# A change to a kernel

A Trainium2 kernel in raw Bass. Each change is traced through the code before it is run; then its result is given, and at the end why.

## The inputs

From the reference program:

~~~python
D_MODEL = 1024
BATCH = 1
SEQ = 512
DEPTH = 1
HEAD_DIM = 64
N_FOX_HEADS = 8
N_SB_HEADS = 8
FOX_WIDTH = N_FOX_HEADS * HEAD_DIM
SB_WIDTH = N_SB_HEADS * HEAD_DIM
MIX_WIDTH = FOX_WIDTH + SB_WIDTH
IN_COLS = 3 * FOX_WIDTH + 3 * SB_WIDTH + N_FOX_HEADS
Q_BLOCK = 128
N_MEM = 256
N_MEM_HEADS = 4
MEM_HEAD_DIM = D_MODEL // N_MEM_HEADS
D_FF = ((8 * D_MODEL // 3 + 255) // 256) * 256
CONV_WIDTH = 3
EPS = 1e-6
DEPTH_2 = 2
CHUNK = 64
N_A = DEPTH_2 // 2
N_B = DEPTH_2 - N_A
GMLP_BLOCK = 128
GATE_DIM = 2 * D_MODEL
A_GROUPS = 8
A_GROUP_DIM = GATE_DIM // A_GROUPS
B_HEADS = 8
QK_NOPE = 128
QK_ROPE = 64
V_HEAD = 128
Q_LORA = 384
KV_LORA = 256
ROPE_THETA = 10000.0
D_FF_2 = 4 * D_MODEL
_drawn_inputs = setup_inputs
def setup_inputs(seed=0):
    out = dict(first_inputs(seed))
    for name, value in second_inputs(seed + 1).items():
        if name != "x":
            out[name + "_2"] = value
    return out
def setup_inputs(seed=0):
    import zlib
    import numpy as np
    out = dict(_drawn_inputs(seed))
    spreads = {}
    factors = {'fox_out_g': 4.748,
     'sb_out_g': 4.637,
     'xattn_norm_g': 8.0,
     'mem_norm_g': 8.0,
     'ffn_norm_g': 4.35,
     'conv_b': 4.477,
     'a_ln_v_g_2': 4.817,
     'a_ln_v_b_2': 8.0,
     'b_q_norm_g_2': 8.0,
     'kv_src_norm_g_2': 4.44,
     'kv_a_norm_g_2': 3.653}
    for name, (base, spread) in spreads.items():
        noise = np.random.default_rng([zlib.crc32(name.encode()), seed]).standard_normal(out[name].shape)
        drawn = base * np.exp(spread * noise) if base else spread * noise
        out[name] = __import__('jax').numpy.asarray(drawn.astype(out[name].dtype))
    for name, factor in factors.items():
        out[name] = (out[name] * factor).astype(out[name].dtype)
    return out
~~~

## The kernel

This version passes the check below. Parts that the changes do not touch are left out, as marked.

~~~python
from contextlib import ExitStack
import numpy as np
import concourse.bass as bass
from concourse import mybir
F32 = mybir.dt.float32
F32R = mybir.dt.float32r
I32 = mybir.dt.int32
ALU = mybir.AluOpType
ACT = mybir.ActivationFunctionType
AX = mybir.AxisListType
P = 128
S = 512
D = 1024
KT = D // P
TT = S // P
NMEM = 256
MT = NMEM // P
HEADS = 8
HD = 64
# ... lines 20 to 24 left out
NOPE, ROPE, VH = 128, 64, 128
# ... lines 26 to 31 left out
PIECES = 2
# ... lines 33 to 46 left out
class Count:
    def __init__(self):
        self.n = 0
def weight_stream(w):
    def columns(name, first, n=COLS, tiles=2):
# ... lines 52 to 55 left out
    def rows(name, granule):
        v = w[name].rearrange("(k p) n -> p k n", p=P)
        def parts(raw):
            return [(raw.rearrange("p (k n) -> p k n", k=2), v[:, 2 * granule:2 * granule + 2, :])]
        return SLOT, KT, parts, 0
    def quarter(name, granule, half, tiles=4):
        v = w[name].rearrange("(k p) n -> p k n", p=P)
        def parts(raw):
            return [(raw.rearrange("p (k n) -> p k n", k=4), v[:, 4 * granule:4 * granule + 4, 512 * half:512 * half + 512])]
        return SLOT, tiles, parts, 0
    def tokens(name, block):
        return [quarter(name, 0, block, tiles=1), quarter(name, 1, block, tiles=3)]
# ... lines 68 to 72 left out
    def q_heads(pair):
        v = w["b_w_q_b_2"].rearrange("(k p) n -> p k n", p=P)
        def parts(raw):
            d = raw[:, 0:3 * 512].rearrange("p (k n) -> p k n", n=512)
            out = []
            for j in range(2):
                at = (2 * pair + j) * (NOPE + ROPE)
# ... lines 80 to 85 left out
        v = w["kv_w_b_2"].rearrange("(k p) n -> p k n", p=P)
        return SLOT, 8, lambda raw: [(raw.rearrange("p (k n) -> p k n", k=2), v[:, :, 1024 * c:1024 * c + 1024])], 0
    def mlp(up, down):
        u = lambda g: columns(up, COLS * g)
# ... lines 90 to 101 stand in the diff
        out += [g(2 * n + 1), v(2 * n + 1), g(2 * n + 2), v(2 * n + 2)] + down("w_down", n)
    out += [rows("w_down", 10)]
    gate_u = [columns("a_w_in_2", COLS * c) for c in range(8)]
    for n in range(4):
        out += [("tiles", 2)] * (n == 3) + tokens("a_w_in_2", GATE // 512 + n)
    out += [("tiles", 2)]
    out += gate_u[0:7] + [("tiles", 4)] + gate_u[7:8]
    for n in range(4):
        first, second = down("a_w_out_2", n)
        out += [first, ("tiles", 4 if n < 3 else 0), second]
    not_shared = sum(item[0] != "tiles" for item in out)
# ... lines 113 to 119 left out
def build(nc, w, out):
# ... lines 121 to 123 left out
    with ExitStack() as ctx:
        def sb(name, shape, dt=F32):
            return ctx.enter_context(nc.sbuf_tensor(name, shape, dt))
        def sem(name):
            return ctx.enter_context(nc.semaphore(name))
# ... lines 129 to 132 left out
        h_hi = sb("h_hi", [P, KT, S], F32R)
        h_lo = sb("h_lo", [P, KT, S], F32R)
        g_hi = sb("g_hi", [P, 4, S], F32R)
        g_lo = sb("g_lo", [P, 4, S], F32R)
        vec = sb("vec", [P, NVEC])
        ident = sb("ident", [P, P])
        ones = sb("ones", [P, P])
        causal = sb("causal", [P, P])
# ... lines 141 to 148 stand in the diff
        arena = sb("arena", [P, 21504])
        def at(start, *shape):
            n = int(np.prod(shape))
            v = arena[:, start:start + n]
            if len(shape) == 2:
                return v.rearrange("p (a b) -> p a b", b=shape[1])
            return v
        x_stage, mem_stage = at(0, TT, D), at(14336, MT, D)
        vec_stage = at(12288, 3, P)
# ... lines 158 to 173 stand in the diff
        lat_q, lat_kv, lat_sq = at(0, 3, S), at(1536, 2, S), at(4096, 5, S)
        mla_q, mla_k, mla_v, mla_qr = at(0, 8, S), at(4096, 8, S), at(8192, TT, 1024), at(12288, 8, S)
        rope_k, rope_t = at(18432, S), at(18944, S)
        ang, turns, pos_i = at(20480, S), at(20992, S), at(6656, S)
        rope_a, rope_b = at(20480, S), at(20992, S)
        y_final, out_stage = at(4096, KT, S), at(8192, TT, D)
        OUT_PIECES = [(half, t) for half in range(2) for t in range(TT)]
        neg_max, row_sum, row_inv = small[:, 0:2], small[:, 2:4], small[:, 4:6]
        eps_t, invf, phase = small[:, 6:7], small[:, 7:8], small[:, 8:9]
        one_col, b_forget = small[:, 9:10], small[:, 10:11]
# ... lines 184 to 187 left out
        bank = [ctx.enter_context(nc.psum_tensor(f"bank{i}", [P, S], F32)) for i in range(8)]
        tile_bank, s_bank, pt_bank, o_bank = bank[0:4], bank[4:6], bank[6], bank[7]
        col_bank, stat_bank = pt_bank, o_bank
# ... lines 191 to 201 left out
        tile_full = sem("tile_full")
        tile_taken = sem("tile_taken")
        vec_t = sem("vec_t")
        hi_done = sem("hi_done")
        h_ready = sem("h_ready")
# ... lines 207 to 212 left out
        act_own = sem("act_own")
        act_out = sem("act_out")
        t_made = sem("t_made")
        s_full = sem("s_full")
        s_masked = sem("s_masked")
        s_taken = sem("s_taken")
        p_ready = sem("p_ready")
        pt_full = sem("pt_full")
        pt_taken = sem("pt_taken")
# ... lines 222 to 227 stand in the diff
        out_vector = sem("out_vector")
        out_scalar = sem("out_scalar")
        stored = sem("stored")
# ... lines 231 to 234 left out
        def quarter_view(t, slot):
            return t[:, slot, :].rearrange("p (k n) -> p k n", k=4)
        def gain(name, i=0):
            c = COLUMN[name] + i
            return vec[:, c:c + 1]
        def out_banks(tiles):
# ... lines 241 to 253 stand in the diff
        passed, loads = 0, [0, 0]
        stream, NOT_SHARED = weight_stream(w)
        for item in stream:
            passed += item[1]
            if item[0] != "tiles":
# ... lines 259 to 267 left out
        def split_piece(c, j):
            size, _, _, used = CHUNKS[c]
            at = slice(j * size // PIECES, (j + 1) * size // PIECES)
# ... lines 271 to 276 left out
        def _(sp):
            x_cols = x_in.rearrange("(t p) n -> p t n", p=P)
            for c, (_, _, parts, _) in enumerate(CHUNKS):
# ... lines 280 to 289 left out
                for dst, src in parts(raw[:, c % 2, :]):
                    sp.dma_start(dst, src).then_inc(w_loaded[c % 2], 16)
            for k in range(4):
                half, t = OUT_PIECES[2 * k]
# ... lines 294 to 300 left out
        def _(pool):
            def in_turn(n, ins):
                ins.then_inc(consts, 1)
                pool.wait_ge(consts, n)
            G = nc.gpsimd
# ... lines 306 to 315 left out
            in_turn(11, G.memset(chunked[0:64, 64:128], MASKED))
            in_turn(12, G.affine_select(out=ident[:], in_=ident[:], compare_op=ALU.not_equal, fill=1.0, base=0,
                                        pattern=[[-1, P]], channel_multiplier=1))
            in_turn(13, G.affine_select(out=causal[:], in_=causal[:], compare_op=ALU.is_ge, fill=MASKED, base=0,
# ... lines 320 to 325 stand in the diff
                G.tensor_tensor(lo, src, hi.bitcast(F32), ALU.subtract).then_inc(w_split_pool, 1)
        @block.tensor
        def _(pe):
            chunk, tile, h_n, g_n, stats = Count(), Count(), Count(), Count(), Count()
            unit, group = Count(), Count()
            def wait_chunk():
                pe.wait_ge(w_split, by_vector(chunk.n + 1))
                if SHARED[chunk.n]:
                    pe.wait_ge(w_split_pool, by_pool(chunk.n + 1))
            def next_bank():
                if tile.n >= 4:
                    pe.wait_ge(tile_taken, tile.n - 3)
                return tile_bank[tile.n % 4]
            def full(last):
                last.then_inc(tile_full, 1)
                tile.n += 1
            def split_sum(dst, stationary, moving, arrive=None, part=None):
                n = len(stationary)
                for k in part or range(n):
                    (a_hi, a_lo), (b_hi, b_lo) = stationary[k], moving[k]
                    if arrive is not None:
                        pe.wait_ge(h_ready, arrive + k + 1)
# ... lines 348 to 351 left out
            def h_tiles(n=KT, first=0, cut=slice(0, S)):
                return [(h_hi[:, first + k, cut], h_lo[:, first + k, cut]) for k in range(n)]
# ... lines 354 to 356 left out
            def w_tiles(n, cut, view=cols_view):
                slot = chunk.n % 2
                return [(view(w_hi, slot)[:, k, cut], view(w_lo, slot)[:, k, cut]) for k in range(n)]
            def by_feature(tiles=2, moving=None, arrive=None, n_tokens=S):
                wait_chunk()
                for j in range(tiles):
                    dst = next_bank()[:, 0:n_tokens]
                    full(split_sum(dst, w_tiles(KT, slice(P * j, P * j + P)), moving or h_tiles(),
                                   arrive if j == 0 else None))
                chunk.n += 1
# ... lines 367 to 424 left out
            def stat(acc, tokens=S, by_col=False, bank=stat_bank, col_at=0):
                pe.wait_ge(acc_ready, stats.n + 1)
                if group.n:
                    pe.wait_ge(o_taken, group.n)
# ... lines 429 to 445 left out
            def attention(kind, units, scores, values, n_after=lambda s: None, v_tiles=0):
                n = len(units)
                per = GROUP[kind]
                first, first_group = unit.n, group.n
                pe.wait_ge(tile_taken, tile.n - v_tiles)
                v_end = tile.n
                for s in range(n + 3):
                    if s < n:
                        u = first + s
                        if u >= 2:
                            pe.wait_ge(s_taken, u - 1)
                        h, i = units[s]
                        scores(h, i, s_bank[u % 2][:, 0:keys(kind, i)]).then_inc(s_full, 1)
                    if 0 <= s - 3 < n:
# ... lines 460 to 462 left out
                        if s == 3:
                            pe.wait_ge(tile_taken, v_end)
                        if (s - 3) % per == 0:
                            pe.wait_ge(o_taken, first_group + (s - 3) // per)
                        values(h, i, prob_t[:, u % 2, :]).then_inc(pv_done, 1)
                        if (s - 3) % per == per - 1:
                            group.n += 1
# ... lines 470 to 476 stand in the diff
                            last = nc.tensor.transpose(pt_bank[:, P * k:P * k + P],
                                                       prob[:, u % 2, P * k:P * k + P], ident[:])
                        last.then_inc(pt_full, 1)
                    n_after(s)
                unit.n += n
            def several(ops):
                for j, (dst, a, b, first, last) in enumerate(ops):
                    ins = nc.tensor.matmul(dst, a, b, start=first, stop=last)
                return ins
            pe.wait_ge(consts, CONSTANTS)
            pe.wait_ge(vec_loaded, 16)
            for g, rows in enumerate(VECTORS):
                n = sum(r for _, r in rows)
# ... lines 490 to 527 stand in the diff
            by_feature()
            turn(mem_stage, MT, NMEM, [mem_loaded])
            by_feature(1)
            by_feature()
            by_feature()
            stat(sq_mem[:, 0, :], NMEM, by_col=True)
# ... lines 534 to 561 stand in the diff
            for c in range(3):
                by_feature()
            def mem_scores(h, i, dst):
                return several([(dst, mem_q[:, 2 * h + k, P * i:P * i + P], mem_k[:, 2 * h + k, :], k == 0, k == 1)
# ... lines 566 to 709 left out
        def _(dve):
# ... lines 711 to 713 left out
            def keep_order(ins):
                ins.then_inc(own, 1)
                mine.n += 1
            def settle():
                dve.wait_ge(own, mine.n)
            low_n = Count()
            def split_low(pieces=PIECES):
                for _ in range(pieces):
                    if low_n.n < PIECES * len(CHUNKS):
                        c, j = low_n.n // PIECES, low_n.n % PIECES
                        low_n.n += 1
                        if j == 0 or not SHARED[c]:
                            hi, lo, src = split_piece(c, j)
                            dve.wait_ge(w_hi_done, PIECES * c + j + 1)
                            V.tensor_tensor(lo, src, hi.bitcast(F32), ALU.subtract).then_inc(w_split, 1)
            def take(fn):
                dve.wait_ge(tile_full, tile.n + 1)
                b = tile_bank[tile.n % 4]
                fn(b).then_inc(tile_taken, 1)
                tile.n += 1
            def low_half(lo, hi, src, scale, ready):
                dve.wait_ge(hi_done, hi_n.n + 1)
                hi_n.n += 1
                if scale is None:
                    V.tensor_tensor(lo, src, hi.bitcast(F32), ALU.subtract).then_inc(ready, 1)
                else:
                    V.scalar_tensor_tensor(lo, src, scale, hi.bitcast(F32), ALU.mult, ALU.subtract).then_inc(ready, 1)
# ... lines 741 to 743 left out
            def lo_g(granule, j, src):
                p = 2 * (granule % 2) + j
                low_half(g_lo[:, p, :], g_hi[:, p, :], src, None, g_ready)
                g_n.n += 1
# ... lines 748 to 762 left out
            def finish_rstd(row, col=None):
                stats.n += 1
                dve.wait_ge(std_done, stats.n)
                ins = V.reciprocal(row, row)
                if col is not None:
                    keep_order(ins)
                    ins = V.reciprocal(col, col)
                keep_order(ins)
                settle()
            def back_tile(n):
                take(lambda b: V.tensor_tensor(x[:, n, :], b[:], x[:, n, :], ALU.add))
            def back(last=None):
                for n in range(KT):
                    back_tile(n)
                    if last and n >= 1:
                        lo_h(n - 1, last)
                if last:
                    lo_h(KT - 1, last)
            def down(last=None, then=lambda: None):
                for n in range(KT):
                    back_tile(n)
                    if last and n >= 1:
                        lo_h(n - 1, last)
                    if n == 3:
                        split_low()
                if last:
                    lo_h(KT - 1, last)
                    return
                then()
                split_low()
            def scaled(dst, by, factor=None):
                def fn(b):
                    if factor is None:
                        return V.tensor_tensor(dst, b[:], by, ALU.mult)
                    return V.scalar_tensor_tensor(dst, b[:], factor, by, ALU.mult, ALU.mult)
                return fn
            def attention(kind, units, mask, out_group, between):
                n, per = len(units), GROUP[kind]
                first = unit.n
                for s in range(n + 4):
                    if 0 <= s - 2 < n:
# ... lines 804 to 812 stand in the diff
                            settle()
                            V.tensor_tensor(prob[:, u % 2, 0:nk], prob[:, u % 2, 0:nk],
                                            stick[:, S - nk + 1:S + 1], ALU.mult).then_inc(p_ready, 1)
                        else:
                            keep_order(V.reciprocal(row_inv[:, u % 2:u % 2 + 1], row_sum[:, u % 2:u % 2 + 1]))
                            settle()
                            V.tensor_scalar(prob[:, u % 2, 0:nk], prob[:, u % 2, 0:nk],
                                            row_inv[:, u % 2:u % 2 + 1], None, ALU.mult).then_inc(p_ready, 1)
                    between(s)
                    if s < n:
# ... lines 823 to 826 left out
                        dve.wait_ge(s_full, u + 1)
                        if mask is not None:
                            ins = V.tensor_tensor(b[:, nk - P:nk], b[:, nk - P:nk], mask[:], ALU.add)
# ... lines 830 to 832 left out
                        if kind != "sb":
                            ins = V.tensor_reduce(neg_max[:, u % 2:u % 2 + 1], b[:, 0:nk], AX.X, ALU.max, negate=True)
                        ins.then_inc(s_masked, 1)
                    if 0 <= s - 3 < n and (s - 3) % per == per - 1:
                        dve.wait_ge(pv_done, first + s - 3 + 1)
# ... lines 838 to 843 left out
            split_low()
            for n in range(KT):
                take(lambda b: V.tensor_copy(x[:, n, :], b[:]))
# ... lines 847 to 855 stand in the diff
                take(lambda b: V.tensor_tensor(mem_k[:, n, :], b[:, 0:NMEM], rstd[:, 1, 0:NMEM], ALU.mult))
            def mem_values_of(c):
                def two_tokens(b):
                    for t in range(MT):
                        last = V.tensor_scalar(mem_v[:, t, COLS * c:COLS * c + COLS], b[:, COLS * t:COLS * t + COLS],
# ... lines 861 to 880 stand in the diff
                for t in range(TT):
                    take(lambda b: V.tensor_scalar(fox_v[:, t, :], b[:], rstd_col[:, t:t + 1], None, ALU.mult))
# ... lines 883 to 892 stand in the diff
            dve.wait_ge(tile_taken, tile.n)
            dve.wait_ge(f_loaded, 16)
            V.tensor_scalar(f_z[0:8, :], f_z[0:8, :], b_forget[0:8], None, ALU.add).then_inc(t_made, 1)
# ... lines 896 to 901 left out
            acts.n += 1
            dve.wait_ge(act_out, acts.n)
            keep_order(V.tensor_scalar(f_z[0:8, :], f_z[0:8, :], 0.0, None, ALU.min))
# ... lines 905 to 978 stand in the diff
            for n in range(KT):
                take(scaled(mem_q[:, n, :], rstd[:, 0, :], 256 ** -0.5))
                if n in (1, 3, 5):
                    split_low()
            def mem_group(g, b):
                lows_done()
                V.tensor_copy(t_buf[:, :, 256 * (g % 2):256 * (g % 2) + 256],
                              b[:].rearrange("p (j n) -> p j n", j=2)).then_inc(o_taken, 1)
# ... lines 987 to 1011 left out
            def gated(pair):
                def w_col(name, j):
                    return gain(name, 2 * pair + (j % 2) + 22 * (j // 2))
                for j in range(4):
                    acts.n += 1
                    dve.wait_ge(act_out, acts.n)
# ... lines 1018 to 1311 left out
        def _(act):
# ... lines 1313 to 1330 left out
            def beside(steps):
                return lambda s: split_high(1) if s + 1 in steps else None
# ... lines 1333 to 1335 left out
            def squares(s, n, src):
                A(s[:, n, :], src, ACT.Square).then_inc(sq_done, 1)
            def high_half(dst, src, scale=1.0):
                A(dst, src, ACT.Copy, scale=scale).then_inc(hi_done, 1)
                hi_n.n += 1
# ... lines 1341 to 1348 left out
            def root(row, col, row_src, col_src, width):
                stats.n += 1
                act.wait_ge(stat_full, stats.n)
                if row is not None:
                    ins = A(row, row_src, ACT.Sqrt, scale=1.0 / width, bias=eps_t)
                if col is not None:
                    ins = A(col, col_src, ACT.Sqrt, scale=1.0 / width, bias=eps_t)
                ins.then_inc(std_done, 1)
            def back(last=False, name=None):
                if not last:
                    tile.n += KT
                    split_high()
                    return
                for n in range(KT):
                    taken()
                    prep(n, name)
                split_high()
            def down(last=False, name=None, then=lambda: None):
# ... lines 1367 to 1374 left out
                act.wait_ge(tile_full, tile.n)
                then()
                split_high()
            def hi_g(granule, from_t=True):
                for j in range(2):
                    if from_t:
                        made.n += 1
                        act.wait_ge(t_made, made.n)
                    high_half(g_hi[:, 2 * (granule % 2) + j, :], t_buf[:, j, :])
            def attention(kind, units, n_after=lambda s: None, n_group=lambda g: None):
                n, per = len(units), GROUP[kind]
                first = unit.n
                for s in range(n + 4):
                    if 0 <= s - 2 < n:
# ... lines 1389 to 1394 left out
                        A(prob_t[:, u % 2, 0:nk], pt_bank[:, 0:nk], ACT.Copy).then_inc(pt_taken, 1)
                    if s < n:
# ... lines 1397 to 1401 left out
                            act.wait_ge(pt_full, u - 1)
                        src, dst = s_bank[u % 2][:, 0:nk], prob[:, u % 2, 0:nk]
                        if kind == "sb":
# ... lines 1405 to 1412 stand in the diff
                unit.n += n
            m_hi = g_hi[:].rearrange("p a b -> p (a b)").rearrange("p (k n) -> p k n", n=NMEM)
            split_high()
# ... lines 1416 to 1431 left out
            act.wait_ge(t_made, made.n)
            A(f_a[0:8, :], f_z[0:8, :], ACT.Abs).then_inc(act_own, 1)
            act.wait_ge(act_own, 1)
            A(f_a[0:8, :], f_a[0:8, :], ACT.Exp, scale=-1.0).then_inc(act_own, 1)
            act.wait_ge(act_own, 2)
            A(f_a[0:8, :], f_a[0:8, :], ACT.Ln, bias=one_col[0:8]).then_inc(act_out, 1)
            acts.n += 1
            tile.n += 4 + 4
            split_high()
# ... lines 1441 to 1483 stand in the diff
            tile.n += 8
            start_tile, start_group = tile.n, 8
            def mem_split(g):
                if g % 2:
                    act.wait_ge(o_taken, start_group + g + 1)
                    if g // 2 >= 2:
                        act.wait_ge(tile_full, start_tile + 8 * (g // 2 - 1))
# ... lines 1491 to 1496 left out
            def up(granule):
                for j in range(4):
# ... lines 1499 to 1502 left out
                    A(conv_y[:, j, :], conv_u[:, j, 2:], ACT.Identity, scale=gain("conv_w2", c),
                      bias=gain("conv_b", c)).then_inc(act_out, 1)
                    acts.n += 1
                made.n += 4
                for j in range(2):
                    act.wait_ge(t_made, made.n - 3 + j)
                    A(conv_s[:, j, :], conv_y[:, j, :], ACT.Silu).then_inc(act_out, 1)
# ... lines 1510 to 1522 left out
            for n in range(KT):
                A(sq_normed[:, n, :], x[:, n, :], ACT.Square, scale=gain("final_norm_g", n)).then_inc(sq_done, 1)
# ... lines 1525 to 1656 left out
    rows = dict(a)
# ... lines 1658 to 1677 left out
~~~

## The check

Each version is built for the chip and then run in the instruction-level simulator with its race detector on. The run must end, and the outputs must be finite and agree with the reference within bounds. A version can fail by a data race, a semaphore race, a deadlock, NaN or inf, wrong values, a read of memory that it has not written, or a refusal by the build. The simulator fills memory that was never written with NaN and refuses most reads of bytes that still belong to an earlier tile.

## Change 1, to the kernel above

~~~diff
--- before.py
+++ after.py
@@ -90,12 +90,12 @@
         return [x for n in range(8) for x in (u(2 * n), u(2 * n + 1), quarter(down, n, 0), quarter(down, n, 1))]
     g = lambda n: columns("w_up", COLS * n)
     v = lambda n: columns("w_up", D_FF + COLS * n)
-    down = lambda name, n: [quarter(name, n, half) for half in range(2)]
     w_in = lambda kind, n=2: [columns("w_in", HEADS * HD * kind + COLS * c) for c in range(n)]
     mkv = lambda *cs: [columns("w_mkv", COLS * c, tiles=2 if c < 4 else 1) for c in cs]
+    down = lambda name, n: [quarter(name, n, half) for half in range(2)]
     out = [("tiles", KT)] + w_in(0) + [("tiles", KT), columns("w_in", 6 * HEADS * HD, n=HEADS, tiles=1)]
-    out += w_in(1) + tokens("w_in", 2) + mkv(0, 1, 2, 3) + w_in(3) + w_in(4) + tokens("w_in", 5) + mkv(4, 5, 6)
-    out += [rows("w_out", c) for c in range(2)] + mkv(7) + [rows("w_out", c) for c in range(2, 4)]
+    out += w_in(1) + tokens("w_in", 2) + mkv(0, 1, 2, 3) + w_in(3) + w_in(4) + tokens("w_in", 5)
+    out += [("tiles", 4)] + mkv(4, 5, 6, 7) + down("w_out", 0) + [("tiles", 4)] + down("w_out", 1)
     out += [columns("w_mq", COLS * c) for c in range(4)] + [rows("w_mo", c) for c in range(4)]
     out += [g(0), v(0)]
     for n in range(5):
@@ -141,8 +141,6 @@
         strict = sb("strict", [P, P])
         chunked = sb("chunked", [P, P])
         rstd = sb("rstd", [P, 2, S])
-        neg_c = sb("neg_c", [P, S], F32R)
-        pick = sb("pick", [P, HEADS], F32R)
         rstd_col = sb("rstd_col", [P, 12])
         small = sb("small", [P, 48])
         biases = sb("biases", [P, 2, P])
@@ -158,16 +156,17 @@
         mem_t = at(19456, KT, NMEM)
         sq_mem, sq_x = at(16384, KT, NMEM), at(8192, KT, S)
         sq, sq_normed = at(0, KT, S), at(4096, KT, S)
-        sq_fox = at(18432, 4, S)
-        fox_q, fox_k, fox_v, mix_o = at(0, 8, S), at(4096, 4, S), at(6144, TT, S), at(8192, KT, S)
-        sq_sb = mix_o[:, 0:4, :]
+        fox_q, fox_k, fox_v = at(0, 8, S), at(4096, 8, S), at(8192, TT, S)
+        sb_k, mixed = at(4096, 4, S), at(10240, TT, S)
+        squared, row_stats = at(19456, S), at(19968, 80)
         mem_k, mem_v = at(12288, KT, NMEM), at(14336, MT, D)
         mem_q = at(0, KT, S)
         prob, prob_t, keep = at(16384, 2, S), at(17408, 2, S), at(18432, 2, S)
         t_buf, r_buf, t_four = at(19456, 2, S), at(20480, 2, S), at(19456, 4, S)
         stick = at(20480, S + 1)
         f_z, f_a = at(12800, S), at(13312, S)
-        rstd_fox, rstd_kv = at(19456, S), at(17408, S)
+        rstd_kv = at(17408, S)
+        row_sums, row_invs, mix_ss, mix_rs = row_stats[:, 0:32], row_stats[:, 32:64], row_stats[:, 64:68], row_stats[:, 68:72]
         conv_u, conv_y, conv_s = at(4096, 4, S + 2), at(6656, 4, S), at(8704, 2, S)
         gm_v, gm_u = at(0, TT, GATE), at(8192, 16, S)
         bs_all, ws_t, ws_sum, ws_stage = at(16384, 8, P), at(17408, 8, P), at(18432, 8, P), at(8192, 8, P)
@@ -222,6 +221,8 @@
         pv_done = sem("pv_done")
         o_taken = sem("o_taken")
         c_ready = sem("c_ready")
+        c_loaded = sem("c_loaded")
+        q_filled = sem("q_filled")
         gm_ready = sem("gm_ready")
         y_ready = sem("y_ready")
         out_full = sem("out_full")
@@ -241,13 +242,15 @@
             four = [tile_bank[(tiles + q) % 4] for q in range(4)]
             return four + [s_bank[0], s_bank[1], o_bank, four[0]]
         UNITS = [(h, i) for h in range(8) for i in range(TT)]
-        BACK_STEPS = range(15, 35, 2)
+        BLOCKS = [(h, i) for i in range(TT) for h in range(HEADS)]
+        FOX_FILL = [2] * 8 + [1] * 16 + [0] * 12
+        MIX_STEPS = range(31, 35)
         MEM_UNITS = [(h, i) for h in range(MEM_HEADS) for i in range(TT)]
-        FOX_PIECES, SB_PIECES = (4, 6, 13, 15, 21, 23, 29, 31), (4, 5, 8, 9, 12, 13, 17, 19, 31, 32)
+        FOX_PIECES, SB_PIECES = (5, 6, 9, 10, 18, 20, 26, 28), (1, 2, 7, 8, 11, 12, 16, 18, 21, 23)
         MEM_PIECES, MLA_PIECES = (2, 3, 13, 14, 17, 18), (5, 6, 21, 22, 29, 30)
         GATED_HI = [g_hi[:, 0:4, :], h_hi[:, 0:4, :], h_hi[:, 4:8, :], g_hi[:, 0:4, :]]
         GATED_LO = [g_lo[:, 0:4, :], h_lo[:, 0:4, :], h_lo[:, 4:8, :], g_lo[:, 0:4, :]]
-        GROUP = {"fox": 2 * TT, "sb": 2 * TT, "mem": 2, "mla": TT}
+        GROUP = {"fox": HEADS, "sb": HEADS, "mem": 2, "mla": TT}
         def keys(kind, i):
             return NMEM if kind == "mem" else P * (i + 1)
         CHUNKS, ENDS, LOADS = [], [], []
@@ -320,6 +323,15 @@
                                         pattern=[[-1, P]], channel_multiplier=1))
             in_turn(CONSTANTS, G.affine_select(out=strict[:], in_=strict[:], compare_op=ALU.is_gt, fill=MASKED, base=0,
                                                pattern=[[-1, P]], channel_multiplier=1))
+            pool.wait_ge(tile_full, KT)
+            G.memset(fox_q[HD:HD + 1, :, :], 1.0).then_inc(q_filled, 1)
+            pool.wait_ge(c_ready, 1)
+            for h in range(HEADS):
+                pool.dma_start(fox_k[HD:HD + 1, h, :], f_z[h:h + 1, :]).then_inc(c_loaded, 16)
+            pool.wait_ge(s_full, len(BLOCKS))
+            of_pair = fox_q.rearrange("p (a j) n -> p j a n", j=2)
+            G.memset(of_pair[HD:P, 0, :, :], 0.0).then_inc(q_filled, 1)
+            G.memset(of_pair[0:HD, 1, :, :], 0.0).then_inc(q_filled, 1)
             for c in range(NOT_SHARED, len(CHUNKS)):
                 hi, lo, src = split_piece(c, 1)
                 pool.wait_ge(w_hi_done, PIECES * c + 2)
@@ -470,7 +482,10 @@
                     if 0 <= s - 2 < n:
                         u = first + s - 2
                         h, i = units[s - 2]
-                        pe.wait_ge(p_ready, u + 1)
+                        if kind == "fox":
+                            pe.wait_ge(s_taken, u + 1)
+                        else:
+                            pe.wait_ge(p_ready, u + 1 - len(BLOCKS))
                         if u >= 1:
                             pe.wait_ge(pt_taken, u)
                         for k in range(keys(kind, i) // P):
@@ -490,38 +505,39 @@
                 last = nc.tensor.transpose(s_bank[0][:, P * g:P * g + n], vec_stage[0:n, g, :], ident[0:n, 0:n])
             last.then_inc(vec_t, 1)
             turn(x_stage, TT, S, x_loaded)
-            def mem_keys(s):
-                j, quarter = s % 8 // 4, s % 4
-                if s % 8 == 0:
+            def mem_keys(piece):
+                j, quarter = piece % 8 // 4, piece % 4
+                if piece % 8 == 0:
                     wait_chunk()
                 dst = next_bank()[:, 0:NMEM] if quarter == 0 else tile_bank[tile.n % 4][:, 0:NMEM]
                 last = split_sum(dst, w_tiles(KT, slice(P * j, P * j + P)), mem_tiles(),
                                  part=range(2 * quarter, 2 * quarter + 2))
                 if quarter == 3:
                     full(last)
-                if s % 8 == 7:
+                if piece % 8 == 7:
                     chunk.n += 1
-            def mem_values_of(s):
-                t, half = s % 4 // 2, s % 2
-                if s % 4 == 0:
+            def mem_values_of(piece):
+                t, half = piece % 4 // 2, piece % 2
+                if piece % 4 == 0:
                     wait_chunk()
-                b = next_bank() if s % 4 == 0 else tile_bank[tile.n % 4]
+                b = next_bank() if piece % 4 == 0 else tile_bank[tile.n % 4]
                 last = split_sum(b[:, COLS * t:COLS * t + COLS], mem_tiles(slice(P * t, P * t + P)),
                                  w_tiles(KT, slice(0, COLS)), part=range(4 * half, 4 * half + 4))
-                if s % 4 == 3:
+                if piece % 4 == 3:
                     full(last)
                     chunk.n += 1
+            def turn_mixed(n):
+                b = next_bank()
+                for t in range(TT):
+                    last = nc.tensor.transpose(b[:, P * t:P * t + P], mixed[:, t, P * n:P * n + P], ident[:])
+                full(last)
             def fox_scores(h, i, dst):
-                q = fox_q[:, h, P * i:P * i + P]
-                n = P * (i + 1)
-                return several([(dst, q, fox_k[:, h // 2, 0:n], True, False),
-                                (dst, pick[:, h:h + 1].to_broadcast([P, P]), neg_c[:, 0:n], False, True)])
+                return several([(dst, fox_q[0:HD + 1, h, P * i:P * i + P], fox_k[0:HD + 1, h, 0:P * (i + 1)], True, True)])
             def sb_scores(h, i, dst):
-                return several([(dst, fox_q[:, h, P * i:P * i + P], fox_k[:, h // 2, 0:P * (i + 1)], True, True)])
+                return several([(dst, fox_q[:, h, P * i:P * i + P], sb_k[:, h // 2, 0:P * (i + 1)], True, True)])
             def head_values(h, i, pt):
-                r = HD * (h % 2)
-                return several([(o_bank[r:r + HD, P * i:P * i + P], fox_v[:, k, HD * h:HD * h + HD],
-                                 pt[:, P * k:P * k + P], k == 0, k == i) for k in range(i + 1)])
+                return several([(o_bank[:, HD * h:HD * h + HD], pt[:, P * k:P * k + P],
+                                 fox_v[:, k, HD * h:HD * h + HD], k == 0, k == i) for k in range(i + 1)])
             by_feature(arrive=h_n.n)
             h_n.n += KT
             stat(sq_x[:, 0, :], by_col=True)
@@ -534,28 +550,61 @@
             by_token()
             pe.wait_ge(h_ready, h_n.n + KT)
             h_n.n += KT
-            pe.wait_ge(c_ready, 1)
-            attention("fox", UNITS, fox_scores, head_values, lambda s: mem_keys(s - 3) if s >= 3 else None,
-                      v_tiles=4)
-            by_feature()
-            stat(sq_fox[:, 0, :])
-            for c in range(3):
+            pe.wait_ge(c_loaded, 16 * HEADS)
+            pe.wait_ge(q_filled, 1)
+            piece = Count()
+            def beside_fox(s):
+                for _ in range(FOX_FILL[s]):
+                    mem_keys(piece.n)
+                    piece.n += 1
+            attention("fox", BLOCKS, fox_scores, head_values, beside_fox, v_tiles=4)
+            for c in range(4):
                 by_feature()
             by_token()
+            pe.wait_ge(q_filled, 3)
             def beside_sb(s):
-                if 3 <= s < 15:
-                    mem_values_of(s - 3)
-                elif s in BACK_STEPS:
-                    n = BACK_STEPS.index(s)
-                    back(n // KT, [n % KT], in_h=True)
-            attention("sb", UNITS, sb_scores, head_values, beside_sb, v_tiles=4)
-            back(1, range(2, 6), in_h=True)
-            stat(sq_sb[:, 0, :])
-            back(1, range(6, KT), in_h=True)
-            for piece in range(4):
-                mem_values_of(piece)
-            back(2, in_h=True)
-            back(3)
+                if s < 4:
+                    if s == 0:
+                        pe.wait_ge(t_made, 2)
+                    turn_mixed(s)
+                if 2 <= s < 18:
+                    mem_values_of(s - 2)
+                if s in MIX_STEPS:
+                    of_fox(0, [s - MIX_STEPS[0]])
+            def of_fox(half, tiles):
+                if tiles[0] == 0:
+                    wait_chunk()
+                    pe.wait_ge(tile_taken, fox_end)
+                for n in tiles:
+                    dst = next_bank()
+                    full(split_sum(dst[:], w_tiles(4, slice(P * n, P * n + P), quarter_view), h_tiles(4)))
+                if tiles[-1] == 3:
+                    chunk.n += 1
+            fox_end = tile.n + 4
+            attention("sb", BLOCKS, sb_scores, head_values, beside_sb, v_tiles=4)
+            of_fox(1, range(4))
+            pe.wait_ge(t_made, 3)
+            for n in range(4):
+                turn_mixed(n)
+            sb_end = tile.n
+            moving = [(g_hi[:, k, :], g_lo[:, k, :]) for k in range(4)]
+            wait_chunk()
+            first = tile.n
+            for k in range(4):
+                pe.wait_ge(tile_taken, sb_end - 3 + k)
+                for n in range(4):
+                    if k == 0:
+                        pe.wait_ge(tile_taken, first + n - 3)
+                    last = split_sum(tile_bank[(first + n) % 4][:], w_tiles(4, slice(P * n, P * n + P), quarter_view),
+                                     moving, part=range(k, k + 1))
+                    if k == 3:
+                        full(last)
+            chunk.n += 1
+            wait_chunk()
+            for n in range(4):
+                dst = next_bank()
+                full(split_sum(dst[:], w_tiles(4, slice(P * n, P * n + P), quarter_view), moving))
+            chunk.n += 1
             by_feature(arrive=h_n.n)
             h_n.n += KT
             stat(sq[:, 0, :])
@@ -804,9 +853,13 @@
                         u = first + s - 2
                         h, i = units[s - 2]
                         nk = keys(kind, i)
-                        dve.wait_ge(s_taken, u + 1)
-                        if kind == "sb":
-                            dve.wait_ge(p_ready, u)
+                        if kind != "fox":
+                            dve.wait_ge(s_taken, u + 1)
+                        if kind == "fox":
+                            pass
+                        elif kind == "sb":
+                            if u > len(BLOCKS):
+                                dve.wait_ge(p_ready, u - len(BLOCKS))
                             k_rev = keep[:, u % 2, 0:nk][:, ::-1]
                             keep_order(V.tensor_tensor_scan(stick[:, S - nk:S][:, ::-1], k_rev, k_rev, 1.0,
                                                             ALU.mult, ALU.min))
@@ -847,9 +900,6 @@
                 if n:
                     lo_h(n - 1, "attn_norm_g")
             lo_h(KT - 1, "attn_norm_g")
-            V.tensor_tensor(pick[:], ident[:, 0:HEADS], ident[:, 32:32 + HEADS], ALU.add)
-            for t in range(TT):
-                keep_order(V.tensor_scalar(neg_c[:, P * t:P * t + P], ident[:], 0.0, None, ALU.mult))
             sum_squares(sq_x, KT)
             split_low()
             def mem_keys(n):
@@ -861,20 +911,30 @@
                                                rstd_col[:, 4 + t:5 + t], None, ALU.mult)
                     return last
                 take(two_tokens)
-            def head_queries(each_chunk=lambda: None):
+            def head_queries(rows, each_chunk=lambda: None):
                 for n in range(4):
                     def two_heads(b):
                         for j in range(2):
                             r = slice(HD * j, HD * j + HD)
-                            last = V.scalar_tensor_tensor(fox_q[r, 2 * n + j, :], b[r, :], HD ** -0.5, rstd[r, 0, :],
-                                                          ALU.mult, ALU.mult)
+                            last = V.scalar_tensor_tensor(fox_q[rows(r), 2 * n + j, :], b[r, :], HD ** -0.5,
+                                                          rstd[r, 0, :], ALU.mult, ALU.mult)
                         return last
                     take(two_heads)
                     if n % 2:
                         each_chunk()
-            def head_keys(each_chunk):
+            def fox_keys(each_chunk):
                 for n in range(4):
-                    take(scaled(fox_k[:, n, :], rstd[:, 0, :]))
+                    def two_heads(b):
+                        for j in range(2):
+                            r = slice(HD * j, HD * j + HD)
+                            last = V.tensor_tensor(fox_k[0:HD, 2 * n + j, :], b[r, :], rstd[r, 0, :], ALU.mult)
+                        return last
+                    take(two_heads)
+                    if n % 2:
+                        each_chunk(n // 2)
+            def sb_keys(each_chunk):
+                for n in range(4):
+                    take(scaled(sb_k[:, n, :], rstd[:, 0, :]))
                     if n % 2:
                         each_chunk(n // 2)
             def head_values():
@@ -883,10 +943,7 @@
                     if t == 0:
                         split_low()
             finish_rstd(rstd[:, 0, :], rstd_col[:, 0:4])
-            for n in range(8):
-                r = slice(HD, P) if n % 2 == 0 else slice(0, HD)
-                V.memset(fox_q[r, n, :], 0.0)
-            head_queries(lambda: split_low())
+            head_queries(lambda r: slice(0, HD), lambda: split_low())
             for n in range(KT):
                 take(lambda b: V.tensor_copy(mem_t[:, n, :], b[:, 0:NMEM]))
             take(lambda b: V.tensor_tensor(f_z[0:8, :], b[0:8, :], rstd[0:8, 0, :], ALU.mult))
@@ -905,74 +962,73 @@
             settle()
             keep_order(V.tensor_tensor(f_a[0:8, :], f_a[0:8, :], f_z[0:8, :], ALU.subtract))
             settle()
-            keep_order(V.tensor_tensor_scan(f_z[0:8, :], one_col[0:8].to_broadcast([8, S]), f_a[0:8, :], 0.0,
-                                            ALU.mult, ALU.add))
-            settle()
-            keep_order(V.tensor_scalar(neg_c[0:8, :], f_z[0:8, :], 1.0, None, ALU.mult))
-            settle()
-            V.tensor_tensor(neg_c[32:40, :], f_z[0:8, :], neg_c[0:8, :].bitcast(F32), ALU.subtract).then_inc(c_ready, 1)
-            head_keys(lambda c: split_low() if c == 0 else None)
+            V.tensor_tensor_scan(f_z[0:8, :], one_col[0:8].to_broadcast([8, S]), f_a[0:8, :], 0.0,
+                                 ALU.mult, ALU.add).then_inc(c_ready, 1)
+            fox_keys(lambda c: split_low() if c == 0 else None)
             finish_rstd(rstd[:, 1, 0:NMEM], rstd_col[:, 4:6])
             split_low()
             head_values()
-            def out_to(first_tile):
+            def mixed_group(kind):
                 def fn(g, b):
-                    V.tensor_copy(mix_o[:, first_tile + g, :], b[:]).then_inc(o_taken, 1)
+                    if kind == "sb":
+                        V.tensor_copy(mixed[:, g, :], b[:]).then_inc(o_taken, 1)
+                        return
+                    inv = row_invs[:, HEADS * g:HEADS * g + HEADS]
+                    keep_order(V.reciprocal(inv, row_sums[:, HEADS * g:HEADS * g + HEADS]))
+                    settle()
+                    V.tensor_tensor(mixed[:, g, :].rearrange("p (h n) -> p h n", n=HD),
+                                    b[:].rearrange("p (h n) -> p h n", n=HD),
+                                    inv.rearrange("p (h a) -> p h a", a=1).to_broadcast([P, HEADS, HD]),
+                                    ALU.mult).then_inc(o_taken, 1)
                 return fn
-            def normed(n):
-                name, row, i = ("fox_out_g", rstd_fox, n) if n < 4 else ("sb_out_g", rstd[:, 1, :], n - 4)
-                V.scalar_tensor_tensor(mix_o[:, n, :], mix_o[:, n, :], gain(name, i), row,
-                                       ALU.mult, ALU.mult).then_inc(t_made, 1)
+            def normed():
+                acts.n += 1
+                dve.wait_ge(act_out, acts.n)
+                keep_order(V.reciprocal(mix_rs, mix_rs))
+                settle()
+                for t in range(TT):
+                    ins = V.tensor_scalar(mixed[:, t, :], mixed[:, t, :], mix_rs[:, t:t + 1], None, ALU.mult)
+                ins.then_inc(t_made, 1)
                 made.n += 1
+            def take_mixed(hi, lo, name, n):
+                dve.wait_ge(hi_done, hi_n.n + 1)
+                hi_n.n += 1
+                take(lambda b: V.scalar_tensor_tensor(lo[:, n, :], b[:], gain(name, n), hi[:, n, :].bitcast(F32),
+                                                      ALU.mult, ALU.subtract))
+            keys_ready = [s for s in range(len(BLOCKS)) for _ in range(FOX_FILL[s])]
             def beside_fox(s):
-                if s >= 7 and s % 4 == 3:
-                    mem_keys((s - 7) // 4)
+                for n in range(KT):
+                    if s == keys_ready[4 * n + 3] + 1:
+                        mem_keys(n)
                 if s in FOX_PIECES:
                     split_low(1)
-            attention("fox", UNITS, causal, out_to(0), beside_fox)
-            sum_squares(sq_fox, 4)
-            split_low()
-            head_queries(lambda: split_low())
-            head_keys(lambda c: split_low() if c == 0 else None)
-            finish_rstd(rstd_fox)
+            attention("fox", BLOCKS, causal, mixed_group("fox"), beside_fox)
+            split_low()
+            normed()
+            head_queries(lambda r: r, lambda: split_low())
+            sb_keys(lambda c: split_low() if c == 0 else None)
             split_low()
             head_values()
             keep_order(V.memset(stick[:, S:S + 1], 1.0))
             settle()
             def beside_sb(s):
-                if s < 4:
-                    normed(s)
-                elif 6 <= s < 10:
-                    n = s - 6
-                    low_half(h_lo[:, n, :], h_hi[:, n, :], mix_o[:, n, :], None, h_ready)
-                if s in (7, 11, 15):
-                    mem_values_of((s - 7) // 4)
-                elif s - 1 in BACK_STEPS:
-                    back_tile(BACK_STEPS.index(s - 1) % KT)
+                if 1 <= s < 5:
+                    take_mixed(h_hi, h_lo, "fox_out_g", s - 1)
+                if s in (6, 10, 14, 18):
+                    mem_values_of((s - 6) // 4)
+                elif s - 1 in MIX_STEPS:
+                    back_tile(s - 1 - MIX_STEPS[0])
                 if s in SB_PIECES:
                     split_low(1)
-            attention("sb", UNITS, strict, out_to(4), beside_sb)
-            def low_of_mix(n):
-                low_half(h_lo[:, n, :], h_hi[:, n, :], mix_o[:, n, :], None, h_ready)
-            sum_squares(sq_sb, 4)
-            for n in range(2, 6):
+            attention("sb", BLOCKS, strict, mixed_group("sb"), beside_sb)
+            normed()
+            split_low()
+            for n in range(4, 8):
                 back_tile(n)
-            finish_rstd(rstd[:, 1, :])
-            normed(4)
-            normed(5)
-            back_tile(6)
-            back_tile(7)
-            split_low()
-            for n in (6, 7):
-                normed(n)
-                low_of_mix(n - 2)
-            mem_values_of(3)
-            lo_g(3, 0, mix_o[:, 6, :])
-            lo_g(3, 1, mix_o[:, 7, :])
-            split_low()
-            back()
-            split_low()
-            back("xattn_norm_g")
+            for n in range(4):
+                take_mixed(g_hi, g_lo, "sb_out_g", n)
+            split_low()
+            down("xattn_norm_g")
             sum_squares(sq, KT)
             split_low()
             finish_rstd(rstd[:, 0, :])
@@ -1405,8 +1461,8 @@
                             A(dst, src, ACT.Sigmoid)
                             A(keep[:, u % 2, 0:nk], src, ACT.Sigmoid, scale=-1.0).then_inc(s_taken, 1)
                         else:
-                            A(dst, src, ACT.Exp, bias=neg_max[:, u % 2:u % 2 + 1],
-                              accum_out=row_sum[:, u % 2:u % 2 + 1]).then_inc(s_taken, 1)
+                            total = row_sums[:, u:u + 1] if kind == "fox" else row_sum[:, u % 2:u % 2 + 1]
+                            A(dst, src, ACT.Exp, bias=neg_max[:, u % 2:u % 2 + 1], accum_out=total).then_inc(s_taken, 1)
                     if 0 <= s - 3 < n and (s - 3) % per == per - 1:
                         n_group((s - 3) // per)
                     n_after(s)
@@ -1441,43 +1497,45 @@
             root(rstd[:, 1, 0:NMEM], rstd_col[:, 4:6], stat_bank[:, 0:NMEM], col_bank[:, 0:2], D)
             split_high()
             split_high()
-            def squares_of_group(s, first_tile):
-                def fn(g):
-                    act.wait_ge(o_taken, first_tile + g + 1)
-                    if first_tile:
-                        act.wait_ge(h_ready, 2 * KT + g + 1)
-                    squares(s, g, mix_o[:, first_tile + g, :])
+            def squares_of_group(first_group, steps):
+                def fn(s):
+                    if s >= 11 and (s - 4) % HEADS == HEADS - 1:
+                        g = (s - 4) // HEADS
+                        act.wait_ge(o_taken, first_group + g + 1)
+                        A(squared, mixed[:, g, :], ACT.Square, accum_out=mix_ss[:, g:g + 1]).then_inc(act_own, 1)
+                    if s + 1 in steps:
+                        split_high(1)
                 return fn
-            def fox_halves(s):
-                if 4 <= s < 8:
-                    made.n += 1
-                    act.wait_ge(t_made, made.n)
-                    high_half(h_hi[:, s - 4, :], mix_o[:, s - 4, :])
-                if s + 1 in SB_PIECES:
-                    split_high(1)
-            attention("fox", UNITS, beside(FOX_PIECES), squares_of_group(sq_fox, 0))
+            def mixed_root(n):
+                act.wait_ge(act_own, n)
+                A(mix_rs, mix_ss, ACT.Sqrt, scale=1.0 / 512, bias=eps_t).then_inc(act_out, 1)
+                acts.n += 1
+            def high_of_mixed(hi, name, n):
+                act.wait_ge(tile_full, tile.n + 1)
+                A(hi[:, n, :], tile_bank[tile.n % 4][:], ACT.Copy, scale=gain(name, n)).then_inc(hi_done, 1)
+                hi_n.n += 1
+                tile.n += 1
+            attention("fox", BLOCKS, squares_of_group(0, FOX_PIECES))
+            mixed_root(2 + 4)
             tile.n += 8
-            split_high()
-            root(rstd_fox, None, stat_bank[:], None, 512)
-            for _ in range(5):
+            for _ in range(6):
                 split_high()
             tile.n += 12
-            act.wait_ge(tile_taken, tile.n)
-            attention("sb", UNITS, fox_halves, squares_of_group(sq_sb, 4))
-            tile.n += 1 + 2 * KT + 3
-            root(rstd[:, 1, :], None, stat_bank[:], None, 512)
-            for n in range(4, 8):
-                if n == 6:
-                    split_high()
-                made.n += 1
-                act.wait_ge(t_made, made.n)
-                if n == 6:
-                    act.wait_ge(tile_taken, tile.n)
-                high_half(h_hi[:, n, :] if n < 6 else g_hi[:, n - 4, :], mix_o[:, n, :])
+            made.n += 1
+            def beside_sb(s):
+                if s < 4:
+                    high_of_mixed(h_hi, "fox_out_g", s)
+                squares_of_group(4, SB_PIECES)(s)
+            attention("sb", BLOCKS, beside_sb)
+            mixed_root(2 + 8)
+            made.n += 1
+            tile.n += 4 + 4
             split_high()
-            tile.n += KT
+            tile.n += 4
+            for n in range(4):
+                high_of_mixed(g_hi, "sb_out_g", n)
             split_high()
-            back(True, "xattn_norm_g")
+            down(True, "xattn_norm_g")
             root(rstd[:, 0, :], None, stat_bank[:], None, D)
             for _ in range(3):
                 split_high()
~~~

### Trace

1. Hunks in order.
 - Stream: w_out becomes four `quarter` chunks; `("tiles", 4)` is inserted twice; mkv(4..7) is contiguous.
 - `neg_c` and `pick` are dropped.
 - Arena: `fox_k` 4096..8192 (8 heads), `fox_v` 8192..10240, `mixed` 10240..12288, `sb_k` 4096..6144, `squared` 19456..19968, `row_stats` 19968..20048.
 - New semaphores `c_loaded`, `q_filled`.
 - `BLOCKS`, `FOX_FILL`, `MIX_STEPS`, pieces lists, `GROUP` 8.
 - Pool: three memsets and eight DMAs.
 - PE: transposes gated by s_taken (fox) or p_ready minus 32; mem pieces renumbered; `turn_mixed`, `of_fox`; values with tokens on partitions.
 - DVE: fox normalisation moves to groups; `normed`, `take_mixed`.
 - ACT: `row_sums`, `mixed_root`, `high_of_mixed`, `down`.

2. Does the Pool fill of `fox_q[HD:HD + 1]` collide with x_stage (0..4096)? `pool.wait_ge(tile_full, KT)` follows the eight x transposes, which are its readers. DVE writes only rows 0..63 of fox_q in the fox phase (`rows` gives `slice(0, HD)`). Disjoint.

3. Do the c-row DMAs order with their users? The scan ends `.then_inc(c_ready, 1)` and Pool waits for it. Eight DMAs share c_loaded, but PE waits `16 * HEADS` = 128, the full total, which the Trainium skill's DMA page asks for. f_z (12800) is later overwritten by mem_k[:, 2, :]. That take follows a tile_full that PE raises after its c_loaded wait. Destination row 64 is apart from DVE's rows 0..63. Closed.

4. Second fill: `pool.wait_ge(s_full, len(BLOCKS))` = 32, all fox scores. The zeroed halves are [64:128, even head] and [0:64, odd head]; `head_queries(lambda r: r...)` writes the other halves. PE waits q_filled 3 before sb scores. Every increment comes from Pool, and s_full cannot pass 32 before q_filled reaches 3. Closed.

5. Operands: fox scores contract 65 rows starting at partition 0, both operands in fp32. `fox_k[0:HD, 2n+1]` takes b[64:128] (PSUM) and rstd[64:128] (SBUF); only one tensor input is in PSUM, and there are not two SBUF inputs in different quadrants.

6. p_ready: fox no longer raises it. PE waits `u + 1 - 32`: for u=32 that is 1, for u=63 it is 32. DVE waits `u - 32` only for u>32. For fox, PE waits s_taken u+1 before it transposes prob. Consistent.

7. o_bank: for one i, head h writes columns 64h..64h+63, and each head's group ends before the next starts. `first_mm` clearing the bank's bits therefore harms no open group; finished columns keep their data. Group g is read after pv_done for its last head. Row sums for group g are columns 8g..8g+7, matching u = 8i+h. Their bytes lie in mem_t, whose DVE uses precede s_masked of unit 0, for which ACT waits. Closed on the printed lines.

8. Fox fill: 2*8 + 16 = 32 pieces, four chunks of eight. `mem_keys` pieces run in sequence, and no other tile is opened during fox attention. keys_ready[3] = 1 gives a DVE take at s=2; keys_ready[31] = 23 gives s=24. Closed.

9. Up to s=17, sb attention has two users of the tile banks. Let t0 = tile.n at its start. Lines:
 `if s < 4: ... turn_mixed(s)` and `if 2 <= s < 18: mem_values_of(s - 2)`.
 - s=0: turn_mixed(0), tile.n becomes t0+1.
 - s=1: turn_mixed(1), t0+2.
 - s=2: turn_mixed(2), t0+3. Then mem_values_of(0): `piece % 4 == 0`, so `next_bank()` gives tile_bank[(t0+3)%4]. It writes columns 0..255 with parts 0..3 and does not call `full`, so tile.n stays t0+3.
 - s=3: turn_mixed(3): `b = next_bank()` has tile.n = t0+3, the same bank. Four transposes cover all 512 columns, then `full` makes tile.n t0+4.
 - s=3 still: mem_values_of(1): `b = ... tile_bank[tile.n % 4]` = tile_bank[(t0+4)%4] = tile_bank[t0%4], another bank. Parts 4..7 go there.
 Does anything carry piece 0's partial sum across? Nothing does: it was overwritten by turn_mixed(3).

10. What does piece 1 add onto? Its range is 4..7, so it holds no k=0 start (the flag code in split_sum is left out, but part 0 is where a group must begin). Bank t0%4 last held turn_mixed(0). The Trainium skill's PSUM page says a matmul without `first_mm` adds where the bit is set, and that an fp32 transpose sets it. So columns 0..255 become transposed fox output plus half of the contraction. Piece 2 (s=4, t=1, half 0) starts columns 256..511; bits clear but data in 0..255 stays. Piece 3 finishes and calls `full`: t0+5.

11. Does that unguarded bank reuse race first? Piece 1 skips `next_bank`, so it has no direct wait for tile_taken t0+1. At s=3 PE waits p_ready 2 for the transposes of unit 33. DVE raises that at its s=3, after `take_mixed(... s - 1)` for tile t0 at s=1; ScalarE's read of t0 precedes that through hi_done. VectorE's queue is strict FIFO, so the read is ordered. No race. The turn_mixed(3) overwrite is PE against PE in one bank, in program order.

12. Does it hang? The count of fulls matches: t0+4 after s=3, t0+5 after s=5. DVE takes the mixed tiles at s=1..4 and mem value 0 at s=6, which reads bank (t0+4)%4, fully written and finite. Chunk counts also match the stream. Middle trip, s=6: piece 4 opens t0+5 with next_bank; pieces 5..7 stay in it; nothing intervenes. Last, s=17: piece 15 ends t0+8. Only chunk mkv(4) is damaged.

13. Does the damage reach the output? `mem_v[:, 0, 0:256]` takes these columns times rstd_col[4]. That is all 256 value columns of memory head 0 for memory tokens 0..127, wrong by half the contraction plus unrelated data. It passes through mem attention and w_mo into x. No later line rewrites mem_v.

14. Remaining places. `of_fox` waits tile_taken `fox_end` = t0+4, so h_lo is written. After sb, `turn_mixed` waits t_made 3 (f_z 1, fox normed 2, sb normed 3). sb group 0 overwrites mixed at DVE s=10, after PE's transposes at s≤3, through pv_done. g_hi is overwritten by ACT only after mem values finished reading it. act_own waits 6 and 10 match 2+4 and 2+8. mix_rs is rewritten after DVE's last use. The k-outer loop over four banks starts each bank at k=0 and completes at k=3.

15. Weighing: the overlap of turn_mixed(3) with the open tile of mem_values_of(0) is certain on every schedule, since it lies in PE program order. On a chip it gives finite, wrong memory values. No race, hang or uninitialised read was found ahead of it. A builder or simulator objection to continuing a group in another bank is possible but is not shown by any printed line. The forecast is wrong values.

Verdict before the run: it gives wrong values (chance of passing: 4 in 100).

### Result

The version deadlocked.

~~~text
DeadlockException: Deadlock detected!
simulate(): machine quiescent with 29 timeline(s) still parked — deadlock:
  core 0 I-11315: parked on SemWait { wait: SyncWait { sync_type: semaphore, id: 129, ant_name: Some("s_full"), wait_mode: sem_ge_imm, wait_value: Some(6), wait_reg: None }, receive_overhead_ns: 7 }
  core 0 I-1210: parked on SemWait { wait: SyncWait { sync_type: semaphore, id: 113, ant_name: Some("w_split"), wait_mode: sem_ge_imm, wait_value: Some(18), wait_reg: None }, receive_overhead_ns: 12 }
  core 0 I-14667: parked on SemWait { wait: SyncWait { sync_type: semaphore, id: 133, ant_name: Some("pt_full"), wait_mode: sem_ge_imm, wait_value: Some(4), wait_reg: None }, receive_overhead_ns: 4 }
[cut]
~~~

## Trying a fix

One timeline waits for w_split 18, which is PIECES * 9: both pieces of chunk 8, mkv(1). That wait is likely TensorE's in wait_chunk. FOX_FILL issues two memory-key pieces per step, so piece 8 opens chunk 8 at s=4. FOX_PIECES splits it at steps 5 and 6. VectorE has passed step 5's split and waits for s_full 6; ScalarE, also at s=5, waits for pt_full 4. Only TensorE's s=5 raises those; step 6 is never reached. The cut message's remainder is unseen. A chunk opened at step s needs its last split by s+1. Chunks 9 and 10, opened at 8 and 16, also break this (10 and 20). Moving FOX_PIECES keeps the fill. Step 9's overlap of turn_mixed(3) with an open tile needs mending too.

~~~diff
--- before.py
+++ after.py
@@ -247,5 +247,5 @@
         MIX_STEPS = range(31, 35)
         MEM_UNITS = [(h, i) for h in range(MEM_HEADS) for i in range(TT)]
-        FOX_PIECES, SB_PIECES = (5, 6, 9, 10, 18, 20, 26, 28), (1, 2, 7, 8, 11, 12, 16, 18, 21, 23)
+        FOX_PIECES, SB_PIECES = (2, 3, 6, 7, 14, 15, 26, 28), (1, 2, 7, 8, 11, 12, 16, 18, 21, 23)
         MEM_PIECES, MLA_PIECES = (2, 3, 13, 14, 17, 18), (5, 6, 21, 22, 29, 30)
         GATED_HI = [g_hi[:, 0:4, :], h_hi[:, 0:4, :], h_hi[:, 4:8, :], g_hi[:, 0:4, :]]
@@ -564,8 +564,8 @@
             pe.wait_ge(q_filled, 3)
             def beside_sb(s):
-                if s < 4:
-                    if s == 0:
-                        pe.wait_ge(t_made, 2)
-                    turn_mixed(s)
+                if s == 0:
+                    pe.wait_ge(t_made, 2)
+                    for n in range(4):
+                        turn_mixed(n)
                 if 2 <= s < 18:
                     mem_values_of(s - 2)
~~~

Chunks 8, 9 and 10 are now split by steps 3, 7 and 15, before TensorE opens them at 4, 8 and 16. Their slots are freed in time: chunk 7 ends at s=3, chunk 8 at s=7. All four transposes now close their tiles before mem_values_of(0) opens one at s=2; its bank waits for the first mixed take. The piece count stays eight. The main risk is the new down("xattn_norm_g") call, whose ScalarE lines are partly left out. Chance of passing: 66 in 100.

The patched version passed the check.

The pass confirms that the fox loop ends with the earlier splits and that the values agree; no chip ran it. The patch cures both faults: it moves the splits, and each mixed tile closes before a memory tile opens. `FOX_FILL` stays. The patch gives up the spread of the four `turn_mixed` calls over s=0 to s=3, as all now stand at s=0. The hunks were not tested apart. The printed lines show no further place. The try's numbering of the splits rests partly on left-out lines: the printed VectorE calls before fox attention split only seven chunks. The message fixes the count at eight, since TensorE was past chunk 7's wait for 16 and the piece at s=5 did not bring the count to 18.

## Why change 1 failed

The rule that decides the case is that each engine runs its loop in order: a wait cannot count on a split that stands behind another engine's wait for the waiter's own next step. Before the change `mem_keys(s - 3)` ran one piece per step. Chunks 8, 9 and 10 opened at s=11, 19 and 27, after split steps 6, 15 and 23.

The second fault's rule is in `next_bank()`: it reserves nothing, and only `full` advances `tile.n`. A tile that `next_bank()` opens and that is spread over steps must close before `next_bank()` opens another. The old sb windows did not meet: `3 <= s < 15`, then `BACK_STEPS` from 15.

A chip would hang on the first fault too, since the Trainium skill's hang page names unsatisfiable semaphore waits as a cause.

The trace in hindsight. Step 8 went wrong. It counted 32 pieces and the DVE takes, then wrote "Closed" without asking when each chunk's halves are split. Step 12 asked "Does it hang?" only for sb attention and matched chunk totals, not their times.

Setting `[2] * 8` beside `(5, 6, ...)` shows the need at s=4: the half at s=5 can still come, the half at s=6 cannot. With two slots (`chunk.n % 2`), moving the splits earlier also has a limit: chunk 9 cannot take its slot while chunk 7 is in use, which lasts until s=3.

Step 15's "No race, hang or uninitialised read was found ahead of it" missed the hang, so its forecast of wrong values failed: the run stops in fox attention. The bank mix-up of steps 9 and 10 stands in PE program order, but its effect was not run.

Step 10 also misjudged what piece 1 would add onto, if each transpose carries `first_mm`; that flag is not printed. By the rule that step 7 uses, the last transpose of turn_mixed(0) then clears the bits of columns 0..255, so piece 1 overwrites there. The columns would hold half of the contraction alone, and the "plus unrelated data" of step 13 would fail too. On a chip the values would be wrong either way.

To carry over. When a change moves filler matmuls, or the splits that they need, to other loop steps, compare for each weight chunk the step of its `wait_chunk()` with the step at which DVE and ACT split its last half. Equal totals do not rule out a cycle.
